# A change to a kernel

A Trainium2 kernel in raw Bass. Each change is traced through the code before it is run; then its result is given, and at the end why.

## The inputs

From the reference program:

~~~python
D_MODEL = 1024
BATCH = 1
SEQ = 1024
DEPTH = 1
D_MIX = D_MODEL
SB_HEADS = 8
SB_HEAD_DIM = 64
SB_WIDTH = SB_HEADS * SB_HEAD_DIM
GLA_HEADS = 4
GLA_DK = 64
GLA_DV = 128
GLA_KW = GLA_HEADS * GLA_DK
GLA_VW = GLA_HEADS * GLA_DV
GLA_GATE_RANK = 16
GLA_GATE_TAU = 16.0
GLA_CHUNK = 64
Q_BLOCK = 128
D_IN = 3 * SB_WIDTH + 2 * GLA_KW + 2 * GLA_VW + GLA_GATE_RANK
N_GROUPS = 4
EXPERTS_PER_GROUP = 8
N_EXPERTS = N_GROUPS * EXPERTS_PER_GROUP
TOP_K = 2
D_FF_EXPERT = 512
MOE_BLOCK = 128
RMS_EPS = 1e-6
kernel_name = "hymba_stickbreak_gla_hiermoe"
_drawn_inputs = setup_inputs
def setup_inputs(seed: int = 0) -> dict:
    key = jax.random.key(seed)
    ks = jax.random.split(key, 16)
    f32 = jnp.float32
    nrm = lambda k, shape, s: jax.random.normal(k, shape, f32) * s
    return {
        "x": nrm(ks[0], (BATCH, SEQ, D_MODEL), 1.0),
        "ln1_g": 1.0 + nrm(ks[1], (DEPTH, D_MODEL), 0.02),
        "w_in": nrm(ks[2], (DEPTH, D_MODEL, D_IN), D_MODEL ** -0.5),
        "gla_gate_w2": nrm(ks[3], (DEPTH, GLA_GATE_RANK, GLA_KW), GLA_GATE_RANK ** -0.5),
        "gla_gate_b": nrm(ks[4], (DEPTH, GLA_KW), 0.1),
        "gla_norm_g": 1.0 + nrm(ks[5], (DEPTH, GLA_VW), 0.02),
        "w_out": nrm(ks[6], (DEPTH, D_MIX, D_MODEL), D_MIX ** -0.5),
        "ln2_g": 1.0 + nrm(ks[7], (DEPTH, D_MODEL), 0.02),
        "w_group": nrm(ks[8], (DEPTH, D_MODEL, N_GROUPS), D_MODEL ** -0.5),
        "b_group": nrm(ks[9], (DEPTH, N_GROUPS), 0.01),
        "w_expert": nrm(ks[10], (DEPTH, D_MODEL, N_EXPERTS), D_MODEL ** -0.5),
        "b_expert": nrm(ks[11], (DEPTH, N_EXPERTS), 0.01),
        "exp_w_gate": nrm(ks[12], (DEPTH, N_EXPERTS, D_MODEL, D_FF_EXPERT), D_MODEL ** -0.5),
        "exp_w_up": nrm(ks[13], (DEPTH, N_EXPERTS, D_MODEL, D_FF_EXPERT), D_MODEL ** -0.5),
        "exp_w_down": nrm(ks[14], (DEPTH, N_EXPERTS, D_FF_EXPERT, D_MODEL), D_FF_EXPERT ** -0.5),
        "ln_f_g": 1.0 + nrm(ks[15], (D_MODEL,), 0.02),
    }
def setup_inputs(seed=0):
    import zlib
    import numpy as np
    out = dict(_drawn_inputs(seed))
    spreads = {}
    factors = {'gla_norm_g': 3.27, 'b_group': 17.548, 'b_expert': 11.849, 'ln_f_g': 8.171, 'ln2_g': 3.125}
    for name, (base, spread) in spreads.items():
        noise = np.random.default_rng([zlib.crc32(name.encode()), seed]).standard_normal(out[name].shape)
        drawn = base * np.exp(spread * noise) if base else spread * noise
        out[name] = __import__('jax').numpy.asarray(drawn.astype(out[name].dtype))
    for name, factor in factors.items():
        out[name] = (out[name] * factor).astype(out[name].dtype)
    return out
~~~

## The kernel

This version passes the check below. Parts that the changes do not touch are left out, as marked.

~~~python
from contextlib import ExitStack
import numpy as np
import concourse.bass as bass
from concourse import mybir
F32 = mybir.dt.float32
F32R = mybir.dt.float32r
I32 = mybir.dt.int32
U32 = mybir.dt.uint32
ALU = mybir.AluOpType
ACT = mybir.ActivationFunctionType
X = mybir.AxisListType.X
P = 128
T = 1024
D = 1024
NT = T // P
KD = D // P
HALF = 512
NH = T // HALF
SB_HEADS, SB_DIM = 8, 64
SB_PAIRS = SB_HEADS // 2
SB_W = SB_HEADS * SB_DIM
GLA_HEADS, DK, DV = 4, 64, 128
GLA_PAIRS = GLA_HEADS // 2
KW, VW = GLA_HEADS * DK, GLA_HEADS * DV
RANK = 16
TAU = 16.0
D_IN = 3 * SB_W + 2 * KW + 2 * VW + RANK
COL_SB_Q, COL_SB_K, COL_SB_V = 0, SB_W, 2 * SB_W
COL_G_Q = 3 * SB_W
COL_G_K = COL_G_Q + KW
COL_G_V = COL_G_K + KW
COL_G_R = COL_G_V + VW
# ... lines 33 to 39 stand in the diff
EXPERTS = GROUPS * PER_GROUP
LOGITS = GROUPS + EXPERTS
FF = 512
KF = FF // P
CAP = 96
MAX_BLOCKS = EXPERTS + 2 * T // (CAP + 1)
MAX_HALVES = (MAX_BLOCKS + 1) // 2
EPS = 1e-6
SCALE = SB_DIM ** -0.5
# ... lines 49 to 54 left out
        self.eng, self.sem, self.at, self.n = eng, sem, 0, 0
# ... lines 56 to 73 left out
def _build(nc, ctx, a):
# ... lines 75 to 77 left out
    def sem(name, c=None):
        handle = nc.alloc_semaphore(name=name)
        if passing[0]:
            front_sems.append(handle)
        return handle
# ... lines 83 to 86 left out
    ps = ctx.enter_context(nc.psum_tensor("ps", [P, 8, HALF], F32))
# ... lines 88 to 91 left out
    ident = sb("ident", [P, P])
    ones = sb("ones", [P, P])
    eps_t = sb("eps_t", [P, 1])
# ... lines 95 to 99 left out
    V = Chain(nc.vector, chain_v)
    G = Chain(nc.gpsimd, chain_g)
    A = Chain(nc.scalar, chain_a)
# ... lines 103 to 114 left out
        cat = sb("cat", [P, KD, T], F32, c0)
# ... lines 116 to 149 left out
def bank(k, i, n=HALF, p=P):
    return k["ps"][0:p, i, 0:n]
def norm_and_turn(k, c, h_hi, h_lo, xn, w):
    nc, sb, sem, a, ident, ones, V, A = (k[n] for n in ("nc", "sb", "sem", "a", "ident", "ones", "V", "A"))
    w_raw, w_first, w_hi, w_lo, whi_done, wlo_done, projd = (w[n] for n in ("raw", "first", "hi", "lo", "hi_done", "lo_done", "projd"))
    xt = sb("xt", [P, NT, D], F32, c)
    squares = sb("squares", [P, D], F32, c)
# ... lines 157 to 163 left out
    rms_done, xn_done = sem("rms_done", c), sem("xn_done", c)
    turned, hi_done, lo_done = sem("turned", c), sem("hi_done", c), sem("lo_done", c)
# ... lines 166 to 251 left out
def project(pe, k, w_hi, w_lo, h_hi, h_lo, half, out):
    cols = slice(half * HALF, (half + 1) * HALF)
    n = 0
    for kd in range(KD):
        for w, h in ((w_hi, h_hi), (w_hi, h_lo), (w_lo, h_hi)):
            mm = pe.matmul(out, w[:, kd, :], h[:, kd, cols], start=(n == 0), stop=(n == 3 * KD - 1))
            n += 1
    return mm
def stick_breaking(k, c, h_hi, h_lo, cat, w):
    nc, sb, sem, ps, a, ident = (k[n] for n in ("nc", "sb", "sem", "ps", "a", "ident"))
    w_raw, w_hi, w_lo, w_in_s, hi_done, lo_done, projd = (w[n] for n in ("raw", "hi", "lo", "in", "hi_done", "lo_done", "projd"))
    q_f, k_f, v_f = w["q"], w["k"], w["v"]
# ... lines 264 to 267 left out
    never, eye = (sb(n, [P, P], F32R, c) for n in ("never", "eye"))
# ... lines 269 to 272 left out
     pv_done, cat_done, one, mask_made, blank_w2) = (sem(n, c) for n in names)
    w_dram = a["w_in"][0].rearrange("(k p) c -> p k c", p=P)
    BANK_TURN, BANK_O, BANK_P = 4, 6, 7
    order = (*range(1, NT, 2), *range(NT - 2, -1, -2))
    STEPS = SB_PAIRS * NT
# ... lines 278 to 303 left out
    with nc.Block() as block:
# ... lines 305 to 325 left out
            def split_hi(t):
                p, j = divmod(t, 3)
                if p == 0:
                    act.wait_ge(w["first"][j], 16)
                else:
                    act.wait_ge(w_in_s[j], 16 * p)
                if t >= 2:
                    act.wait_ge(projd, 2 * t - 2)
                act.activation(w_hi[:, t % 2], w_raw[:, j], ACT.Copy).then_inc(hi_done, 1)
            def evict(n):
                p, m = divmod(n, 6)
                j, hf = divmod(m, 2)
                act.wait_ge(projd, n + 1)
                src = bank(k, BANK_O + n % 2 if p == 0 else BANK_P)
                dst = (q_f[:, p % 2], k_f[:, p % 2], v_f[:])[j]
                scale = DK ** -0.5 if p == SB_PAIRS and j == 0 else 1.0
                if p < SB_PAIRS and j < 2:
                    dst = (q_hi, k_hi)[j][:, p % 2]
                dst = dst[:, hf * HALF:(hf + 1) * HALF]
                act.activation(dst, src, ACT.Copy, scale=scale).then_inc(qkv_done, 1)
# ... lines 346 to 416 left out
            def split_lo(t):
                dve.wait_ge(hi_done, t + 1)
                dve.tensor_tensor(w_lo[:, t % 2], w_raw[:, t % 3], w_hi[:, t % 2].bitcast(F32), ALU.subtract)\
                   .then_inc(lo_done, 1)
# ... lines 421 to 474 left out
        def _(pe):
# ... lines 476 to 492 left out
            def z(g):
                p, i = g // NT, block_of(g)
                for n, (s, e) in enumerate(chunks(g)):
# ... lines 496 to 500 left out
                    for m, (q_, k_) in enumerate(((q_hi, k_hi), (q_hi, k_lo), (q_lo, k_hi))):
                        for h in range(2):
                            rows = slice(SB_DIM * h, SB_DIM * (h + 1))
# ... lines 504 to 511 left out
            def turn_v(p):
                pe.wait_ge(qkv_done, 6 * p + 6)
                for m in range(2):
                    r = turns["v", p] + m
                    if r >= 2:
                        pe.wait_ge(copied, r - 1)
                    for q in range(4):
                        mm = pe.transpose(ps[:, BANK_TURN + r % 2, q * P:(q + 1) * P],
                                          v_f[:, (4 * m + q) * P:(4 * m + q + 1) * P], ident[:])
                    mm.then_inc(turned, 1)
# ... lines 522 to 533 left out
            def values(g):
                p, i = g // NT, block_of(g)
                pe.wait_ge(copied, turns[g] + len(parts(g)))
                if g >= 1:
                    pe.wait_ge(cat_done, g)
# ... lines 539 to 565 left out
def linear_attention(k, c, h_hi, h_lo, cat, w, wo):
    nc, sb, sem, ps, a, ident, ones, V, A, G = (
        k[n] for n in ("nc", "sb", "sem", "ps", "a", "ident", "ones", "V", "A", "G"))
    w_raw, w_hi, w_lo, w_in_s, hi_done, lo_done, projd = (w[n] for n in ("raw", "hi", "lo", "in", "hi_done", "lo_done", "projd"))
    q_f, k_f, low = w["q"], w["k"], w["v"]
    wo_raw, wo_hi, wo_lo, wo_in, wohi, wolo = wo
    b_all = sb("b_all", [P, 2, T], F32, c)
    vT = sb("vT", [P, 2, T], F32, c)
    v = sb("gv", [P, NT, 2 * DV], F32, c)
    e = sb("e", [P, 2, T], F32, c)
    ql = sb("ql", [P, 2, NT, P // 2], F32, c)
    kl = sb("kl", [P, 2, T], F32, c)
    s_all = sb("s_all", [P, 2, NT, P], F32, c)
    k_dec = sb("k_dec", [P, NT, P], F32, c)
    e_last = sb("e_last", [P, NT], F32, c)
# ... lines 581 to 606 stand in the diff
        @block.sync
        def _(sp):
# ... lines 609 to 619 stand in the diff
            pool.memset(kl[:], 0.0).then_inc(made, 1)
            G.step(pool.memset(masks[:], 1.0))
            for l in range(LEVELS):
                n = 1 << l
# ... lines 624 to 631 left out
                    m = masks[:, l, :]
                G.step(pool.affine_select(out=m, in_=m, compare_op=ALU.is_ge, fill=0.0, base=0,
                                          pattern=lo, channel_multiplier=1))
                G.step(pool.affine_select(out=m, in_=m, compare_op=ALU.is_ge, fill=0.0, base=n - 1,
# ... lines 636 to 648 stand in the diff
                act.wait_ge(w_in_s[t % 3], 16 * (t // 3))
                act.wait_ge(projd, 2 * t - 2)
                act.activation(w_hi[:, t % 2], w_raw[:, t % 3], ACT.Copy).then_inc(hi_done, 1)
            def evict(n):
                t, hf = first + n // 2, n % 2
                act.wait_ge(projd, 2 * first + n + 1)
                src, cols = bank(k, half_bank(n)), slice(hf * HALF, (hf + 1) * HALF)
                if t < R0:
                    act.activation(vT[:, t - V0, cols], src, ACT.Copy).then_inc(out_done, 1)
                elif t < Q1:
                    act.activation(gate_place(0, t - R0)[:, cols], src, ACT.Sigmoid).then_inc(out_done, 1)
                elif t == Q1:
# ... lines 661 to 705 stand in the diff
                act.wait_ge(wo_in[kd], 16)
                act.activation(wo_hi[kd], wo_raw[kd], ACT.Copy).then_inc(wohi, 1)
            act.wait_ge(x_done, 4)
            A.step(act.activation(e[:], b_all[:], ACT.Abs))
            A.step(act.activation(e[:], e[:], ACT.Exp, scale=-1.0))
            act.activation(e[:], e[:], ACT.Ln, bias=1.0).then_inc(ln_done, 1)
            evict(0)
            evict(1)
            split_hi(first + 2)
# ... lines 715 to 769 stand in the diff
                dve.wait_ge(hi_done, t + 1)
                dve.tensor_tensor(w_lo[:, t % 2], w_raw[:, t % 3], w_hi[:, t % 2].bitcast(F32), ALU.subtract)\
                   .then_inc(lo_done, 1)
            def gate_0(n):
                t, hf = first + n // 2, n % 2
# ... lines 775 to 822 stand in the diff
                    else:
                        dve.wait_ge(state_done, (NT - 1) * p + t)
# ... lines 825 to 878 stand in the diff
                dve.wait_ge(small, 48)
                dve.tensor_scalar(b_all[:, pr, hf * HALF:(hf + 1) * HALF], bank(k, n), gb[:, pr:pr + 1], None,
                                  ALU.add).then_inc(x_done, 1)
            dve.wait_ge(x_done, 4)
            dve.wait_ge(ln_done, 1)
            V.step(dve.scalar_tensor_tensor(e[:], b_all[:], 0.0, e[:], ALU.min, ALU.subtract))
            for pr in range(2):
                for t in range(NT):
                    x = e[:, pr, t * P:(t + 1) * P]
                    V.mark(dve.tensor_tensor_scan(b_all[:, pr, t * P:(t + 1) * P], x, x, 0.0, ALU.add, ALU.bypass))
                if pr == 0:
                    split_lo(first + 2)
            V.join()
            to_tile_end(0)
# ... lines 893 to 939 stand in the diff
            def project(n):
                t, hf = first + n // 2, n % 2
                if hf == 0:
                    pe.wait_ge(lo_done, t + 1)
                if n in (4, 5):
                    pe.wait_ge(out_done, n - 3)
# ... lines 946 to 952 stand in the diff
                x = 0
                for kd in range(KD):
                    for w_, h in ((w_hi, h_hi), (w_hi, h_lo), (w_lo, h_hi)):
                        mm = pe.matmul(out, w_[:, t % 2, kd, :], h[:, kd, cols], start=(x == 0), stop=(x == 3 * KD - 1))
# ... lines 957 to 1033 stand in the diff
                pr, hf = divmod(n, 2)
                pe.matmul(bank(k, n), w2[:, pr * P:(pr + 1) * P], low[:, hf * HALF:(hf + 1) * HALF],
                          start=True, stop=True).then_inc(u_done, 1)
            for n in range(5):
                project(n)
            turn_v(0)
            project(5)
            diagonal(0)
            turn_k(0)
# ... lines 1043 to 1072 stand in the diff
                for kd in range(SB_PAIRS):
                    for m, (x_, w_) in enumerate(((w_hi, wo_hi), (w_lo, wo_hi), (w_hi, wo_lo))):
                        pe.matmul(bank(k, hf), x_[:, 0, kd, :], w_[kd][:, hf * HALF:(hf + 1) * HALF],
                                  start=(kd == 0 and m == 0), stop=False)
def expert_tiles(k, c, cat, raw, high, lower):
    sb, sem, a = k["sb"], k["sem"], k["a"]
# ... lines 1079 to 1094 left out
def gather_rows(pool, k, x_g, who, gathered, j):
    pool.indirect_dma_start(x_g[0:CAP, j, :], None, k["h2_dram"][:, :],
                            bass.IndirectOffsetOnAxis(ap=who[j][0:CAP, 0:1], axis=0),
                            bounds_check=T - 1, oob_is_err=False).then_inc(gathered[j], 16)
def mix_and_route(k, c, out_c, cat, cat_parts, tiles, wo, retire):
    nc, sb, sem, ps, a, ident, ones, V, G = (k[n] for n in ("nc", "sb", "sem", "ps", "a", "ident", "ones", "V", "G"))
# ... lines 1101 to 1103 left out
    halves = sb("halves", [P, 2], I32, out_c)
# ... lines 1105 to 1122 left out
    rows = sb("rows", [P, NT, 2, 4], F32, c)
# ... lines 1124 to 1130 left out
    before = sb("before", [P, P], F32, c)
# ... lines 1132 to 1153 left out
        sem(n) for n in names)
# ... lines 1155 to 1242 left out
            def powers(n):
                t0, t1 = batches[n]
                m = t1 - t0
                act.wait_ge(need_exp, 2 * n + 1)
                act.activation(e4[:, 0:m], t4[:, 0:m], ACT.Exp).then_inc(expd, 1)
                if n == 1:
                    split(w_g, g_hi, g_in, ghi, 0)
                act.wait_ge(need_exp, 2 * n + 2)
                act.activation(e2[:, t0:t1], less[:, t0:t1], ACT.Exp).then_inc(expd, 1)
            def split(tile, hi, landed, done, m):
                act.wait_ge(landed[m], 16)
                act.activation(hi[:, 4 * m:4 * m + 4], tile[:, 4 * m:4 * m + 4], ACT.Copy).then_inc(done, 1)
# ... lines 1255 to 1489 left out
    nc, sb, sem, ps, ident, G = (k[n] for n in ("nc", "sb", "sem", "ps", "ident", "G"))
    block_e, block_row, halves = tables
# ... lines 1492 to 1637 left out
            def evict(b, j, i):
                act.wait_ge(d_used, 2 * b + 2)
                act.wait_ge(where_made, 2 * b + 2)
                act.wait_ge(scattered[j], 16 * i + 16)
                act.activation(y[j][0:CAP, :], ps[0:CAP, 2:4, :].rearrange("p b n -> p (b n)"), ACT.Copy,
                               scale=weight[j][0:CAP, 0:1]).then_inc(y_done, 1)
# ... lines 1644 to 1813 left out
    nc, sb, sem, ps, a, ident = (k[n] for n in ("nc", "sb", "sem", "ps", "a", "ident"))
# ... lines 1815 to 1819 left out
    sum1, added, summed, ssd, rmsd, invd, od, stored = (
        sem(f"c_{n}") for n in ("sum1", "added", "summed", "ss", "rms", "inv", "out", "stored"))
# ... lines 1822 to 1856 left out
            def sums(t):
                dve.wait_ge(loads[t], 32)
                dve.tensor_tensor(ya[:, t], ya[:, t], yb[:, t], ALU.add).then_inc(sum1, 1)
                dve.wait_ge(sum1, t // 2 + 1)
                dve.wait_ge(x1_in[t // 4], 16)
                dve.tensor_tensor(x1[:, t], x1[:, t], ya[:, t], ALU.add).then_inc(added, 1)
# ... lines 1863 to 1902 left out
~~~

## The check

Each version is built for the chip and then run in the instruction-level simulator with its race detector on. The run must end, and the outputs must be finite and agree with the reference within bounds. A version can fail by a data race, a semaphore race, a deadlock, NaN or inf, wrong values, a read of memory that it has not written, or a refusal by the build. The simulator fills memory that was never written with NaN and refuses most reads of bytes that still belong to an earlier tile.

## Change 1, to the kernel above

~~~diff
--- before.py
+++ after.py
@@ -33,7 +33,7 @@
 COL_LR = D_IN - P
 TILE_COLS = [x * P + col for x in range(SB_PAIRS) for col in (COL_SB_Q, COL_SB_K, COL_SB_V)]
 TILE_COLS += [COL_G_Q, COL_G_K, COL_LR, COL_G_V, COL_G_V + P, COL_G_R, COL_G_R + P]
-TILE_COLS += [COL_G_Q + P, COL_G_K + P, COL_G_R + 2 * P, COL_G_R + 3 * P, COL_G_V + 2 * P, COL_G_V + 3 * P]
+TILE_COLS += [COL_G_Q + P, COL_G_K + P, COL_G_V + 2 * P, COL_G_V + 3 * P, COL_G_R + 2 * P, COL_G_R + 3 * P]
 GLA_FIRST = 3 * SB_PAIRS + 3
 LEVELS = 7
 GROUPS, PER_GROUP = 4, 8
@@ -581,26 +581,28 @@
     masks = sb("masks", [P, LEVELS, P // 2], F32, c)
     w2, gb, gn, small = (w[n] for n in ("w2", "gb", "gn", "small"))
     spare = sb("spare", [P, 1], F32, c)
-    names = "g_made g_out g_rdone g_vturn g_v g_decay g_dec_e g_dec g_kturn g_kdec g_dif g_exp g_ql g_kl g_diag g_lev " \
-            "g_pred g_upd g_state g_o g_sq g_sum g_rms g_cat g_u g_x g_ln g_gated g_cathi g_catlo".split()
+    names = "g_made g_out g_rdone g_vturn g_v g_decay g_dec_e g_dec g_kturn g_kdec g_dif g_exp g_ql g_kl g_diag g_own " \
+            "g_lev g_pred g_upd g_state g_o g_sq g_sig g_sum g_rms g_cat g_u g_x g_ln g_gated g_cathi g_catlo".split()
     (made, out_done, r_done, vturn, v_done, decay, dec_e, dec, kturn, kdec_done, dif, exp_done, ql_done, kl_done,
-     diag_done, lev_done, pred_done, upd, state_done, o_ready, sq_done, summed, rms_done, cat_done, u_done, x_done,
-     ln_done, gated, cathi, catlo) = (sem(n) for n in names)
+     diag_done, own_done, lev_done, pred_done, upd, state_done, o_ready, sq_done, sig_done, summed, rms_done, cat_done,
+     u_done, x_done, ln_done, gated, cathi, catlo) = (sem(n) for n in names)
     w_dram = a["w_in"][0].rearrange("(k p) c -> p k c", p=P)
-    PREDS = 4 + 2 * LEVELS
-    BANK_K, BANK_U = 6, 6
+    STEPS = GLA_PAIRS * LEVELS
     first = GLA_FIRST
-    V0, R0, Q1, K1, R1, V1 = first, first + 2, first + 4, first + 5, first + 6, first + 8
+    V0, R0, Q1, K1, V1, R1 = first, first + 2, first + 4, first + 5, first + 6, first + 8
     LAST = first + 10
-    HALVES = 2 * (LAST - first)
     def half_bank(n):
-        return 4 + n % 4 if n < 4 else 4 + n % 2 if n < 8 else n % 2 if n < 16 else 6 + n % 2
+        return 4 + n % 4 if n < 4 else 4 + n % 2 if n < 8 or n in (14, 15) else n % 2
+    def turn_bank(p, n):
+        return (2 if p else 6) + n
     def halves(ap, l):
         return ap.rearrange("p (b two n) -> p b two n", two=2, n=1 << l)
     def tile_halves(ap, l):
         return ap.rearrange("p (t b two n) -> p t b two n", t=NT, two=2, n=1 << l)
     def sum_banks(p, h):
-        return ps[:, 4 + 2 * h * p:6 + 2 * h * p, :]
+        return ps[:, 4 * p + 2 * h:4 * p + 2 * h + 2, :]
+    def norm_place(p, h):
+        return kl[:, h] if p else b_all[:, 0] if h else low
     def gate_place(p, h):
         return cat[:, SB_PAIRS + 2 * p + h]
     with nc.Block() as block:
@@ -609,11 +611,20 @@
             for t in range(first + 2, LAST):
                 sp.wait_ge(lo_done, t - 2)
                 sp.dma_start(w_raw[:, t % 3], w_dram[:, :, TILE_COLS[t]:TILE_COLS[t] + P]).then_inc(w_in_s[t % 3], 16)
-            sp.wait_ge(projd, 2 * LAST)
+            sp.wait_ge(lo_done, LAST)
             for kd in range(KD):
+                if kd == 3:
+                    sp.wait_ge(cat_done, 2)
+                if kd == 4:
+                    sp.wait_ge(ql_done, LEVELS)
+                    sp.wait_ge(kl_done, LEVELS)
+                    sp.wait_ge(own_done, 4)
+                    sp.wait_ge(dec, 2)
                 if kd == 6:
-                    sp.wait_ge(ql_done, GLA_PAIRS * LEVELS)
-                    sp.wait_ge(kl_done, GLA_PAIRS * LEVELS)
+                    sp.wait_ge(ql_done, STEPS)
+                    sp.wait_ge(kl_done, STEPS)
+                    sp.wait_ge(own_done, 8)
+                    sp.wait_ge(dec, 4)
                 sp.dma_start(wo_raw[kd], a["w_out"][0, kd * P:(kd + 1) * P, :]).then_inc(wo_in[kd], 16)
         @block.gpsimd
         def _(pool):
@@ -636,13 +647,15 @@
                                           pattern=hi, channel_multiplier=-1))
             pool.memset(s_all[:], 0.0).then_inc(made, 1)
             pool.wait_ge(made, 2)
-            for p in range(GLA_PAIRS):
-                for l in range(LEVELS):
-                    pool.wait_ge(exp_done, LEVELS * p + l + 1)
-                    if p or l >= 2:
-                        pool.wait_ge(lev_done, LEVELS * p + max(l - 1, 0))
-                    pool.tensor_tensor(halves(kl[:, l % 2], l)[:, :, 0, :], halves(k_f[:, p], l)[:, :, 0, :],
-                                       halves(e[:, l % 2], l)[:, :, 0, :], ALU.mult).then_inc(kl_done, 1)
+            for g in range(STEPS):
+                p, l = divmod(g, LEVELS)
+                pool.wait_ge(exp_done, g + 1)
+                if g >= 2:
+                    pool.wait_ge(lev_done, g - 1)
+                if g == LEVELS:
+                    pool.wait_ge(out_done, 12)
+                pool.tensor_tensor(halves(kl[:, g % 2], l)[:, :, 0, :], halves(k_f[:, p], l)[:, :, 0, :],
+                                   halves(e[:, g % 2], l)[:, :, 0, :], ALU.mult).then_inc(kl_done, 1)
         @block.scalar
         def _(act):
             def split_hi(t):
@@ -661,45 +674,48 @@
                     act.activation(q_f[:, 1, cols], src, ACT.Copy, scale=DK ** -0.5).then_inc(out_done, 1)
                 elif t == K1:
                     act.activation(k_f[:, 1, cols], src, ACT.Copy).then_inc(out_done, 1)
-                elif t < V1:
+                elif t < R1:
+                    act.activation(gate_place(1, t - V1)[:, cols], src, ACT.Copy).then_inc(out_done, 1)
+                else:
+                    act.wait_ge(vturn, 8)
                     act.activation(gate_place(1, t - R1)[:, cols], src, ACT.Copy).then_inc(out_done, 1)
-                else:
-                    act.wait_ge(o_ready, NT)
-                    act.activation(vT[:, t - V1, cols], src, ACT.Copy).then_inc(out_done, 1)
-            def decays(p):
-                act.wait_ge(decay, p + 1)
-                if p:
-                    act.wait_ge(state_done, p * (NT - 1))
-                act.activation(e[:, 0], b_all[:, p], ACT.Exp, scale=1.0 / TAU).then_inc(dec_e, 1)
+            def decays_0():
+                act.wait_ge(decay, 1)
+                act.activation(e[:, 0], b_all[:, 0], ACT.Exp, scale=1.0 / TAU).then_inc(dec_e, 1)
                 act.activation(e[:, 1], e[:, 1], ACT.Exp, scale=1.0 / TAU).then_inc(dec_e, 1)
-                act.activation(e_last[:], b_all[:, p, P - 1:T:P], ACT.Exp, scale=1.0 / TAU).then_inc(dec_e, 1)
-            def powers(p, l):
-                act.wait_ge(dif, 2 * (LEVELS * p + l) + 2)
-                act.activation(e[:, l % 2], e[:, l % 2], ACT.Exp, scale=1.0 / TAU).then_inc(exp_done, 1)
-            def gates_1():
-                for h, l in enumerate((LEVELS - 2, LEVELS - 1)):
-                    act.wait_ge(ql_done, l + 1)
-                    act.wait_ge(kl_done, l + 1)
-                    act.wait_ge(out_done, R1 * 2 - 2 * first + 2 * h + 2)
-                    act.activation(e[:, l % 2], gate_place(1, h), ACT.Sigmoid).then_inc(sq_done, 1)
+                act.activation(e_last[:], b_all[:, 0, P - 1:T:P], ACT.Exp, scale=1.0 / TAU).then_inc(dec_e, 1)
+            def decays_1():
+                act.wait_ge(o_ready, 1)
+                act.activation(vT[:, 0], b_all[:, 1], ACT.Exp, scale=1.0 / TAU).then_inc(dec_e, 1)
+                act.wait_ge(decay, 2)
+                act.activation(vT[:, 1], vT[:, 1], ACT.Exp, scale=1.0 / TAU).then_inc(dec_e, 1)
+                act.wait_ge(state_done, NT - 1)
+                act.activation(e_last[:], b_all[:, 1, P - 1:T:P], ACT.Exp, scale=1.0 / TAU).then_inc(dec_e, 1)
+            def powers(g):
+                act.wait_ge(dif, 2 * g + 2)
+                act.activation(e[:, g % 2], e[:, g % 2], ACT.Exp, scale=1.0 / TAU).then_inc(exp_done, 1)
+            def sigmoids_1():
+                act.wait_ge(cat_done, 2)
+                act.wait_ge(out_done, 20)
+                act.wait_ge(dif, 2 * STEPS)
+                for h in range(2):
+                    act.activation(b_all[:, h], gate_place(1, h), ACT.Sigmoid).then_inc(sig_done, 1)
             def squares(p, h):
-                act.wait_ge(o_ready, NT * (p + 1))
+                act.wait_ge(o_ready, p + 1)
                 if h:
                     act.wait_ge(gated, 2 * p + 1)
-                if p == 0:
-                    act.wait_ge(r_done, 6)
-                else:
-                    act.wait_ge(ql_done, 2 * LEVELS)
-                    act.wait_ge(kl_done, 2 * LEVELS)
+                if p:
+                    act.wait_ge(ql_done, STEPS)
+                    act.wait_ge(kl_done, STEPS)
                 o = ps[:, 2 * h:2 * h + 2, :].rearrange("p b n -> p (b n)")
-                act.activation(e[:, h], o, ACT.Square).then_inc(sq_done, 1)
+                act.activation(e[:, h] if p else norm_place(0, h), o, ACT.Square).then_inc(sq_done, 1)
             def logs(p, h):
                 act.wait_ge(summed, 2 * p + h + 1)
                 s = sum_banks(p, h).rearrange("p b n -> p (b n)")
-                act.activation(kl[:, h], s, ACT.Ln, bias=k["eps_t"][:], scale=1.0 / DV).then_inc(ln_done, 1)
+                act.activation(norm_place(p, h), s, ACT.Ln, bias=k["eps_t"][:], scale=1.0 / DV).then_inc(ln_done, 1)
             def roots(p, h):
                 act.wait_ge(ln_done, 2 + 2 * p + h)
-                act.activation(kl[:, h], kl[:, h], ACT.Exp, scale=-0.5).then_inc(rms_done, 1)
+                act.activation(norm_place(p, h), norm_place(p, h), ACT.Exp, scale=-0.5).then_inc(rms_done, 1)
             def table_of(function):
                 A.step(act.activation(spare[:], ones[:, 0:1], function))
             def split_wo(kd):
@@ -715,55 +731,65 @@
             evict(2)
             evict(3)
             split_hi(first + 3)
-            decays(0)
+            decays_0()
             evict(4)
             evict(5)
             split_hi(first + 4)
-            powers(0, 0)
-            powers(0, 1)
+            powers(0)
+            powers(1)
             evict(6)
             evict(7)
             split_hi(first + 5)
-            for l in range(2, LEVELS):
-                powers(0, l)
-                evict(8 + l - 2)
-                if l % 2:
-                    split_hi(first + 6 + l // 2 - 1)
+            powers(2)
+            evict(8)
+            powers(3)
+            evict(9)
+            split_hi(first + 6)
+            powers(4)
+            evict(10)
+            powers(5)
+            evict(11)
+            split_hi(first + 7)
+            powers(6)
+            evict(12)
+            powers(7)
             evict(13)
             split_hi(first + 8)
+            powers(8)
+            squares(0, 0)
+            squares(0, 1)
             evict(14)
+            logs(0, 0)
+            logs(0, 1)
             evict(15)
+            roots(0, 0)
+            roots(0, 1)
             split_hi(first + 9)
-            gates_1()
-            for h in range(2):
-                squares(0, h)
+            powers(9)
+            decays_1()
             evict(16)
-            logs(0, 0)
+            powers(10)
             evict(17)
-            logs(0, 1)
-            for h in range(2):
-                roots(0, h)
+            powers(11)
             evict(18)
+            powers(12)
+            powers(13)
             evict(19)
-            decays(1)
-            powers(1, 0)
-            powers(1, 1)
-            for l in range(2, LEVELS):
-                powers(1, l)
-                if 3 <= l:
-                    split_wo(2 * (l - 3))
-                if 3 <= l < 6:
-                    split_wo(2 * (l - 3) + 1)
             act.wait_ge(projd, 2 * LAST)
+            for kd in range(SB_PAIRS):
+                split_wo(kd)
             act.activation(w_hi[:, 0, 0:SB_PAIRS], cat[:, 0:SB_PAIRS, 0:P], ACT.Copy).then_inc(cathi, 1)
+            sigmoids_1()
+            for kd in range(SB_PAIRS, KD - 1):
+                split_wo(kd)
             table_of(ACT.Ln)
-            for h in range(2):
-                squares(1, h)
-            split_wo(7)
-            for h in range(2):
-                logs(1, h)
-            for h in range(2):
-                roots(1, h)
+            squares(1, 0)
+            squares(1, 1)
+            split_wo(KD - 1)
+            logs(1, 0)
+            logs(1, 1)
+            roots(1, 0)
+            roots(1, 1)
         @block.vector
         def _(dve):
             def split_lo(t):
@@ -775,48 +801,61 @@
                 place = gate_place(0, t - R0)[:, hf * HALF:(hf + 1) * HALF]
                 dve.wait_ge(out_done, n + 1)
                 dve.tensor_tensor(place, bank(k, half_bank(n)), place, ALU.mult).then_inc(r_done, 1)
+            def gate_1(h):
+                dve.wait_ge(sig_done, h + 1)
+                dve.tensor_tensor(gate_place(1, h), gate_place(1, h), b_all[:, h], ALU.mult).then_inc(r_done, 1)
             def take_v(p):
+                if p:
+                    dve.wait_ge(o_ready, p)
                 for n in range(4):
                     dve.wait_ge(vturn, 4 * p + n + 1)
-                    dve.tensor_copy(v[:, 2 * n:2 * n + 2, :].rearrange("p t n -> p (t n)"), bank(k, n)).then_inc(v_done, 1)
-            def exponents(p, l):
-                bl, el = halves(b_all[:, p], l), halves(e[:, l % 2], l)
+                    dve.tensor_copy(v[:, 2 * n:2 * n + 2, :].rearrange("p t n -> p (t n)"),
+                                    bank(k, 2 + n % 2 if p else n)).then_inc(v_done, 1)
+            def exponents(g):
+                p, l = divmod(g, LEVELS)
+                bl, el = halves(b_all[:, p], l), halves(e[:, g % 2], l)
                 n, nb = 1 << l, T >> (l + 1)
                 ref = bl[:, :, 0, n - 1:n].to_broadcast([P, nb, n])
-                if l >= 2:
-                    dve.wait_ge(ql_done, LEVELS * p + l - 1)
-                    dve.wait_ge(kl_done, LEVELS * p + l - 1)
+                if g >= 2:
+                    dve.wait_ge(ql_done, g - 1)
+                    dve.wait_ge(kl_done, g - 1)
                 dve.tensor_tensor(el[:, :, 0, :], ref, bl[:, :, 0, :], ALU.subtract).then_inc(dif, 1)
                 dve.tensor_tensor(el[:, :, 1, :], bl[:, :, 1, :], ref, ALU.subtract).then_inc(dif, 1)
             def to_tile_end(p):
                 bt = b_all[:, p].rearrange("p (t n) -> p t n", n=P)
-                dve.tensor_tensor(e[:, 1].rearrange("p (t n) -> p t n", n=P), bt[:, :, P - 1:P].to_broadcast([P, NT, P]),
+                to = vT[:, 1] if p else e[:, 1]
+                if p:
+                    dve.wait_ge(kturn, 2)
+                dve.tensor_tensor(to.rearrange("p (t n) -> p t n", n=P), bt[:, :, P - 1:P].to_broadcast([P, NT, P]),
                                   bt, ALU.subtract).then_inc(decay, 1)
             def decayed(p):
                 dve.wait_ge(dec_e, 3 * p + 2)
                 dve.wait_ge(vturn, 4 * p + 4)
-                dve.tensor_tensor(vT[:, 1], k_f[:, p], e[:, 1], ALU.mult).then_inc(dec, 1)
-                dve.tensor_tensor(vT[:, 0], q_f[:, p], e[:, 0], ALU.mult).then_inc(dec, 1)
+                from_start, to_end = (vT[:, 0], vT[:, 1]) if p else (e[:, 0], e[:, 1])
+                dve.tensor_tensor(vT[:, 1], k_f[:, p], to_end, ALU.mult).then_inc(dec, 1)
+                dve.tensor_tensor(vT[:, 0], q_f[:, p], from_start, ALU.mult).then_inc(dec, 1)
                 dve.wait_ge(dec, 2 * p + 2)
             def take_k(p):
                 for n in range(2):
                     dve.wait_ge(kturn, 2 * p + n + 1)
                     if p:
-                        dve.wait_ge(o_ready, NT * p)
-                    dve.tensor_copy(k_dec[:, 4 * n:4 * n + 4, :].rearrange("p t n -> p (t n)"), bank(k, BANK_K + n))\
+                        dve.wait_ge(o_ready, p)
+                    dve.tensor_copy(k_dec[:, 4 * n:4 * n + 4, :].rearrange("p t n -> p (t n)"), bank(k, turn_bank(p, n)))\
                        .then_inc(kdec_done, 1)
-            def diagonal(p):
-                dve.wait_ge(diag_done, p + 1)
+            def own_terms(p, h):
+                dve.wait_ge(diag_done, 2 * p + h + 1)
                 if p:
-                    dve.wait_ge(o_ready, NT * p)
+                    dve.wait_ge(o_ready, p)
+                    dve.wait_ge(pred_done, 2 * (LEVELS + 2 + h))
                 eye = ident[:].bitcast(I32).unsqueeze(1).to_broadcast([P, 4, P])
-                for n in range(4):
-                    dve.copy_predicated(s_all[:, n // 2, 4 * (n % 2):4 * (n % 2) + 4, :], eye,
-                                        bank(k, n).rearrange("p (t n) -> p t n", n=P)).then_inc(pred_done, 1)
+                for n in range(2):
+                    dve.copy_predicated(s_all[:, h, 4 * n:4 * n + 4, :], eye,
+                                        bank(k, (2 if p else 2 * h) + n).rearrange("p (t n) -> p t n", n=P))\
+                       .then_inc(own_done, 1)
             def states(p):
                 dve.wait_ge(dec_e, 3 * p + 3)
                 for t in range(NT - 1):
-                    new = ps[:, BANK_U + t // 4, (t % 4) * P:(t % 4 + 1) * P]
+                    new = ps[:, turn_bank(p, t // 4), (t % 4) * P:(t % 4 + 1) * P]
                     dve.wait_ge(upd, 2 * p + 1 + t // 4)
                     if t == 0:
                         ins = dve.tensor_copy(k_dec[:, 0, :], new)
@@ -825,54 +864,48 @@
                         ins = dve.scalar_tensor_tensor(k_dec[:, t, :], k_dec[:, t - 1, :], e_last[:, t:t + 1], new,
                                                        ALU.mult, ALU.add)
                     ins.then_inc(state_done, 1)
-            def queries(p, l):
-                dve.wait_ge(exp_done, LEVELS * p + l + 1)
-                if p or l >= 2:
-                    dve.wait_ge(lev_done, LEVELS * p + max(l - 1, 0))
-                dve.tensor_tensor(ql[:, l % 2].rearrange("p t (b n) -> p t b n", n=1 << l),
+            def queries(g):
+                p, l = divmod(g, LEVELS)
+                dve.wait_ge(exp_done, g + 1)
+                if g >= 2:
+                    dve.wait_ge(lev_done, g - 1)
+                if g == LEVELS:
+                    dve.wait_ge(out_done, 10)
+                dve.tensor_tensor(ql[:, g % 2].rearrange("p t (b n) -> p t b n", n=1 << l),
                                   tile_halves(q_f[:, p], l)[:, :, :, 1, :],
-                                  tile_halves(e[:, l % 2], l)[:, :, :, 1, :], ALU.mult).then_inc(ql_done, 1)
-            def place_level(p, l):
+                                  tile_halves(e[:, g % 2], l)[:, :, :, 1, :], ALU.mult).then_inc(ql_done, 1)
+            def place_level(g):
+                p, l = divmod(g, LEVELS)
                 n, nb = 1 << l, P >> (l + 1)
-                dve.wait_ge(lev_done, LEVELS * p + l + 1)
-                dve.wait_ge(pred_done, PREDS * p + 4 + 2 * l)
+                dve.wait_ge(lev_done, g + 1)
+                dve.wait_ge(pred_done, 2 * g)
+                dve.wait_ge(own_done, 4 if g < LEVELS + 2 else 6 if g == LEVELS + 2 else 8)
+                if p:
+                    dve.wait_ge(o_ready, p)
                 for h in range(2):
                     dst = halves(s_all[:, h].rearrange("p t n -> p (t n)"), l)[:, :, 1, :]
                     dst = dst.rearrange("p (q b) n -> p q b n", q=NT)
                     msk = masks[:, l, :].bitcast(I32).rearrange("p (b n) -> p b n", n=n).unsqueeze(1)\
                         .to_broadcast([P, NT, nb, n])
-                    src = bank(k, 4 + 2 * (l % 2) + h).rearrange("p (q b n) -> p q b n", q=NT, n=n)
+                    src = bank(k, 4 + 2 * (g % 2) + h).rearrange("p (q b n) -> p q b n", q=NT, n=n)
                     dve.copy_predicated(dst, msk, src).then_inc(pred_done, 1)
-            def gates_1():
-                for h, l in enumerate((LEVELS - 2, LEVELS - 1)):
-                    dve.wait_ge(sq_done, h + 1)
-                    dve.tensor_tensor(gate_place(1, h), gate_place(1, h), e[:, l % 2], ALU.mult).then_inc(r_done, 1)
             def gate_out(p):
-                dve.wait_ge(o_ready, NT * (p + 1))
+                dve.wait_ge(r_done, 4 + 2 * p)
+                dve.wait_ge(o_ready, p + 1)
                 for h in (1, 0):
                     o = ps[:, 2 * h:2 * h + 2, :].rearrange("p b n -> p (b n)")
                     if h == 0:
-                        dve.wait_ge(sq_done, 2 * p + 3)
+                        dve.wait_ge(sq_done, 2 * p + 1)
                     dve.scalar_tensor_tensor(gate_place(p, h), o, gn[:, 2 * p + h:2 * p + h + 1], gate_place(p, h),
                                              ALU.mult, ALU.mult).then_inc(gated, 1)
             def normed(p):
                 dve.wait_ge(gated, 2 * p + 2)
                 for h in range(2):
                     dve.wait_ge(rms_done, 2 * p + h + 1)
-                    dve.tensor_tensor(gate_place(p, h), gate_place(p, h), kl[:, h], ALU.mult).then_inc(cat_done, 1)
+                    dve.tensor_tensor(gate_place(p, h), gate_place(p, h), norm_place(p, h), ALU.mult).then_inc(cat_done, 1)
             def split_wo(kd):
                 dve.wait_ge(wohi, kd + 1)
                 dve.tensor_tensor(wo_lo[kd], wo_raw[kd], wo_hi[kd].bitcast(F32), ALU.subtract).then_inc(wolo, 1)
-            def levels(p):
-                place_level(p, 0)
-                for l in range(3, LEVELS + 2):
-                    if l < LEVELS:
-                        exponents(p, l)
-                    if l <= LEVELS:
-                        queries(p, l - 1)
-                    place_level(p, l - 2)
-                    if p == 0 and l in (3, 5, 7):
-                        split_lo(first + 6 + l // 2 - 1)
             for n in range(4):
                 pr, hf = divmod(n, 2)
                 dve.wait_ge(u_done, n + 1)
@@ -893,47 +926,84 @@
             split_lo(first + 3)
             take_v(0)
             decayed(0)
-            exponents(0, 0)
-            exponents(0, 1)
+            exponents(0)
+            exponents(1)
             gate_0(4)
             gate_0(5)
             dve.wait_ge(made, 2)
             take_k(0)
-            diagonal(0)
+            own_terms(0, 0)
+            own_terms(0, 1)
             split_lo(first + 4)
-            queries(0, 0)
+            queries(0)
             gate_0(6)
-            exponents(0, 2)
+            exponents(2)
             gate_0(7)
             states(0)
-            queries(0, 1)
+            queries(1)
             split_lo(first + 5)
-            levels(0)
+            place_level(0)
+            exponents(3)
+            queries(2)
+            place_level(1)
+            split_lo(first + 6)
+            exponents(4)
+            queries(3)
+            place_level(2)
+            exponents(5)
+            queries(4)
+            place_level(3)
+            split_lo(first + 7)
+            exponents(6)
+            queries(5)
+            place_level(4)
+            exponents(7)
+            queries(6)
+            place_level(5)
+            exponents(8)
+            queries(7)
+            place_level(6)
+            split_lo(first + 8)
+            to_tile_end(1)
+            queries(8)
+            gate_out(0)
+            exponents(9)
+            place_level(7)
+            take_v(1)
+            normed(0)
             split_lo(first + 9)
-            gates_1()
-            dve.wait_ge(r_done, 6)
-            gate_out(0)
-            normed(0)
-            dve.wait_ge(cat_done, 2)
-            to_tile_end(1)
-            take_v(1)
             decayed(1)
-            exponents(1, 0)
-            exponents(1, 1)
+            exponents(10)
+            queries(9)
+            place_level(8)
+            own_terms(1, 0)
+            exponents(11)
+            queries(10)
+            place_level(9)
+            own_terms(1, 1)
+            exponents(12)
+            queries(11)
             take_k(1)
-            diagonal(1)
-            queries(1, 0)
-            exponents(1, 2)
+            place_level(10)
+            exponents(13)
+            queries(12)
             states(1)
-            queries(1, 1)
-            levels(1)
-            for kd in range(KD - 1):
+            place_level(11)
+            queries(13)
+            for kd in range(2):
+                split_wo(kd)
+            place_level(12)
+            place_level(13)
+            for kd in range(2, SB_PAIRS):
                 split_wo(kd)
             dve.wait_ge(cathi, 1)
             dve.tensor_tensor(w_lo[:, 0, 0:SB_PAIRS], cat[:, 0:SB_PAIRS, 0:P], w_hi[:, 0, 0:SB_PAIRS].bitcast(F32),
                               ALU.subtract).then_inc(catlo, 1)
+            gate_1(0)
+            gate_1(1)
             gate_out(1)
-            split_wo(KD - 1)
+            for kd in range(SB_PAIRS, KD):
+                split_wo(kd)
             normed(1)
         @block.tensor
         def _(pe):
@@ -946,7 +1016,11 @@
                 elif n in (6, 7):
                     pe.wait_ge(r_done, n - 5)
                 elif n in (8, 9):
-                    pe.wait_ge(pred_done, 4)
+                    pe.wait_ge(own_done, n - 6)
+                elif n in (14, 15):
+                    pe.wait_ge(pred_done, 14)
+                elif n in (16, 17):
+                    pe.wait_ge(ln_done, 2)
                 elif n >= 8:
                     pe.wait_ge(out_done, n - 1)
                 out, cols = bank(k, half_bank(n)), slice(hf * HALF, (hf + 1) * HALF)
@@ -957,77 +1031,98 @@
                         x += 1
                 mm.then_inc(projd, 1)
             def turn_v(p):
-                pe.wait_ge(out_done, 4 if p == 0 else HALVES)
-                if p == 0:
+                pe.wait_ge(out_done, 16 if p else 4)
+                if p:
+                    pe.wait_ge(ln_done, 3)
+                else:
                     pe.wait_ge(x_done, 4)
-                else:
-                    pe.wait_ge(cat_done, 2)
                 for n in range(4):
+                    if p and n >= 2:
+                        pe.wait_ge(v_done, 4 * p + n - 1)
                     for m in range(4):
                         t, h = 2 * n + m // 2, m % 2
-                        mm = pe.transpose(ps[:, n, m * P:(m + 1) * P], vT[:, h, t * P:(t + 1) * P], ident[:])
+                        src = gate_place(1, h) if p else vT[:, h]
+                        mm = pe.transpose(ps[:, 2 + n % 2 if p else n, m * P:(m + 1) * P], src[:, t * P:(t + 1) * P],
+                                          ident[:])
                     mm.then_inc(vturn, 1)
             def diagonal(p):
-                pe.wait_ge(v_done, 4 * p + 4)
+                pe.wait_ge(v_done, 4)
                 for t in range(NT):
                     for h in range(2):
                         rows = slice(DK * h, DK * (h + 1))
                         mm = pe.matmul(ps[:, 2 * h + t // 4, (t % 4) * P:(t % 4 + 1) * P], k_f[rows, p, t * P:(t + 1) * P],
                                        q_f[rows, p, t * P:(t + 1) * P], start=True, stop=True)
+                mm.then_inc(diag_done, 2)
+            def diagonal_of(p, h):
+                if h == 0:
+                    pe.wait_ge(v_done, 8)
+                else:
+                    pe.wait_ge(own_done, 6)
+                rows = slice(DK * h, DK * (h + 1))
+                for t in range(NT):
+                    mm = pe.matmul(ps[:, 2 + t // 4, (t % 4) * P:(t % 4 + 1) * P], k_f[rows, p, t * P:(t + 1) * P],
+                                   q_f[rows, p, t * P:(t + 1) * P], start=True, stop=True)
                 mm.then_inc(diag_done, 1)
             def turn_k(p):
                 pe.wait_ge(dec, 2 * p + 1)
-                pe.wait_ge(out_done, 4 if p == 0 else HALVES)
+                if p:
+                    pe.wait_ge(own_done, 8)
+                else:
+                    pe.wait_ge(out_done, 4)
                 for n in range(2):
                     for m in range(4):
-                        mm = pe.transpose(ps[:, BANK_K + n, m * P:(m + 1) * P], vT[:, 1, (4 * n + m) * P:(4 * n + m + 1) * P],
-                                          ident[:])
+                        mm = pe.transpose(ps[:, turn_bank(p, n), m * P:(m + 1) * P],
+                                          vT[:, 1, (4 * n + m) * P:(4 * n + m + 1) * P], ident[:])
                     mm.then_inc(kturn, 1)
             def updates(p):
                 pe.wait_ge(kdec_done, 2 * p + 2)
                 for t in range(NT - 1):
                     for h in range(2):
                         rows = slice(DK * h, DK * (h + 1))
-                        mm = pe.matmul(ps[rows, BANK_U + t // 4, (t % 4) * P:(t % 4 + 1) * P], k_dec[:, t, rows],
+                        mm = pe.matmul(ps[rows, turn_bank(p, t // 4), (t % 4) * P:(t % 4 + 1) * P], k_dec[:, t, rows],
                                        v[:, t, h * DV:(h + 1) * DV], start=True, stop=True)
                     if t in (3, NT - 2):
                         mm.then_inc(upd, 1)
-            def level(p, l):
-                pe.wait_ge(ql_done, LEVELS * p + l + 1)
-                pe.wait_ge(kl_done, LEVELS * p + l + 1)
-                if l == 0:
+            def level(g):
+                pe.wait_ge(ql_done, g + 1)
+                pe.wait_ge(kl_done, g + 1)
+                if g == 0:
                     pe.wait_ge(r_done, 4)
-                elif l == 1:
-                    pe.wait_ge(state_done, (NT - 1) * (p + 1))
+                elif g == 1:
+                    pe.wait_ge(state_done, NT - 1)
                 else:
-                    pe.wait_ge(pred_done, PREDS * p + 4 + 2 * (l - 1))
+                    pe.wait_ge(pred_done, 2 * (g - 1))
+                if g == LEVELS + 1:
+                    pe.wait_ge(out_done, 16)
                 for t in range(NT):
                     for h in range(2):
                         rows = slice(DK * h, DK * (h + 1))
-                        mm = pe.matmul(ps[:, 4 + 2 * (l % 2) + h, t * (P // 2):(t + 1) * (P // 2)],
-                                       kl[rows, l % 2, t * P:(t + 1) * P], ql[rows, l % 2, t, :], start=True, stop=True)
+                        mm = pe.matmul(ps[:, 4 + 2 * (g % 2) + h, t * (P // 2):(t + 1) * (P // 2)],
+                                       kl[rows, g % 2, t * P:(t + 1) * P], ql[rows, g % 2, t, :], start=True, stop=True)
                 mm.then_inc(lev_done, 1)
             def outputs(p):
-                pe.wait_ge(pred_done, PREDS * (p + 1))
-                if p == 0:
-                    pe.wait_ge(out_done, 16)
+                pe.wait_ge(pred_done, 2 * LEVELS * (p + 1))
+                pe.wait_ge(own_done, 4 * (p + 1))
+                pe.wait_ge(state_done, (NT - 1) * (p + 1))
                 pe.wait_ge(dec, 2 * p + 2)
-                for t in range(NT):
+                for h in (1, 0):
+                    if h == 0:
+                        pe.wait_ge(out_done, 20 if p else 14)
+                    for t in range(NT):
+                        pe.matmul(ps[:, 2 * h + t // 4, (t % 4) * P:(t % 4 + 1) * P], v[:, t, h * DV:(h + 1) * DV],
+                                  s_all[:, h, t, :], start=(t % 4 == 0), stop=False)
+                for t in range(1, NT):
                     for h in range(2):
-                        pe.matmul(ps[:, 2 * h + t // 4, (t % 4) * P:(t % 4 + 1) * P], v[:, t, h * DV:(h + 1) * DV],
-                                  s_all[:, h, t, :], start=True, stop=(t == 0))
-                    for h in range(2 if t else 0):
                         rows = slice(DK * h, DK * (h + 1))
                         mm = pe.matmul(ps[:, 2 * h + t // 4, (t % 4) * P:(t % 4 + 1) * P], k_dec[rows, t - 1, :],
-                                       vT[rows, 0, t * P:(t + 1) * P], start=False, stop=True)
-                    if t:
-                        mm.then_inc(o_ready, 2 if t == 1 else 1)
+                                       vT[rows, 0, t * P:(t + 1) * P], start=False, stop=(t % 4 == 3))
+                mm.then_inc(o_ready, 1)
             def sums(p, h):
-                pe.wait_ge(sq_done, 2 + 2 * p + h + 1)
-                if h and not p:
-                    pe.wait_ge(ln_done, 2)
+                pe.wait_ge(gated, 2 * p + 2)
+                pe.wait_ge(sq_done, 2 * p + h + 1)
+                src = e[:, h] if p else norm_place(0, h)
                 for hf in range(2):
-                    mm = pe.matmul(sum_banks(p, h)[:, hf, :], ones[:], e[:, h, hf * HALF:(hf + 1) * HALF], start=True, stop=True)
+                    mm = pe.matmul(sum_banks(p, h)[:, hf, :], ones[:], src[:, hf * HALF:(hf + 1) * HALF], start=True, stop=True)
                 mm.then_inc(summed, 1)
             pe.wait_ge(small, 48)
             for n in range(4):
@@ -1043,30 +1138,36 @@
             project(6)
             project(7)
             updates(0)
-            level(0, 0)
-            for l in range(1, LEVELS):
-                project(8 + l - 1)
-                level(0, l)
+            level(0)
+            for g in range(1, 6):
+                project(7 + g)
+                level(g)
+            level(6)
+            project(13)
+            outputs(0)
             project(14)
+            for h in range(2):
+                sums(0, h)
             project(15)
-            outputs(0)
+            level(7)
+            turn_v(1)
             project(16)
-            sums(0, 0)
+            level(8)
+            diagonal_of(1, 0)
             project(17)
-            sums(0, 1)
+            level(9)
+            diagonal_of(1, 1)
             project(18)
+            turn_k(1)
+            level(10)
+            updates(1)
+            level(11)
             project(19)
-            turn_v(1)
-            diagonal(1)
-            turn_k(1)
-            updates(1)
-            for l in range(LEVELS):
-                level(1, l)
+            level(12)
+            level(13)
             outputs(1)
             for h in range(2):
                 sums(1, h)
-            pe.wait_ge(gated, 4)
-            pe.wait_ge(sq_done, 6)
             pe.wait_ge(catlo, 1)
             pe.wait_ge(wolo, SB_PAIRS)
             for hf in range(2):
~~~

### Trace

1. Hunks in order.
 - TILE_COLS: the last V tiles now come before the last R tiles.
 - Names and maps: new semaphores `g_own` and `g_sig`; new `half_bank`, `turn_bank`, `sum_banks`, `norm_place`; V1 and R1 swapped.
 - SP: w_out loads wait on `lo_done`, `cat_done`, `ql_done`, `kl_done`, `own_done`, `dec`.
 - Pool: one loop over g = 0..13.
 - ACT: pair-1 V staged in `gate_place(1,h)`; `decays_1`, `sigmoids_1`, norms in `low`, `b_all[:,0]`, `kl`; new order.
 - DVE: `own_terms`, `gate_1`, pair-1 work interleaved with pair 0.
 - PE: bank reuse 0-3 and 4-7, `diagonal_of`, `outputs` with one start per bank, new order.

2. Tile numbering. With `first`=15, V1 = first+6 and R1 = first+8, so n=12..15 are V and n=16..19 are R. TILE_COLS[first+6..9] is V+2P, V+3P, R+2P, R+3P, which agrees. `evict(n)` still increments `out_done` once, so `out_done`=n+1 after it. The waits 10, 12, 16, 20 then name the end of q1, k1, v1 and r1.

3. Project banks. n=8,9 use banks 0,1 and wait `own_done` 2 and 3; `own_terms(0,0)` reads exactly banks 0,1 and makes two increments, so 2 suffices. n=10..13 wait `out_done` n-1, the eviction two back. n=14,15 use 4,5 and wait `pred_done` 14, which is `place_level(6)`, the last reader of banks 4,5. n=16,17 use 0,1 and wait `ln_done` 2: one from the first Ln, one from `logs(0,0)`, the reader of banks 0,1. n=18,19 wait for evictions 16,17. Each reuse has its reader named.

4. Level banks. g even uses 4,5 and g odd 6,7. `level(g)` waits `pred_done` 2(g-1), the placing of g-2. g=8 also follows projections 14,15 in 4,5, and `if g == LEVELS + 1: pe.wait_ge(out_done, 16)` covers them. g=7 goes to 6,7, last read by `place_level(5)`, count 12.

5. Banks 2,3 for pair 1: sums(0,1), then `turn_v(1)` behind `ln_done` 3, which is `logs(0,1)`. Its n=2 waits `v_done` 5 and n=3 waits 6, the copies of the same banks. `diagonal_of(1,0)` waits `v_done` 8, `diagonal_of(1,1)` waits `own_done` 6, `turn_k(1)` waits 8, `updates(1)` waits `kdec_done` 4, and `outputs(1)` waits `state_done` 14. The chain has no gap.

6. Does dropping `start=True` per slice break the sums in `outputs`? For bank 0, t=0 starts and clears the bits of the whole bank; t=1..3 find their columns clear and overwrite. The second loop then adds for t=1..7 where the bits are set; t=0 has no state term. The Trainium skill's PSUM page states this bit rule for exactly such groups. The two K=64 row halves write different banks (0,1 against 2,3). The values are right.

7. Reads of the output banks. `gate_out` reads 2,3 while `squares(p,0)` reads 0,1; then DVE waits `sq_done` 2p+1 and ACT waits `gated` 2p+1, and they swap. `sums(p,h)` waits `gated` 2p+2 and `sq_done` 2p+h+1 before overwriting; for p=1 its banks 4-7 were released by `pred_done` 28 in `outputs(1)`. The removed PE waits `gated` 4 and `sq_done` 6 are replaced by those in `sums(1,h)`.

8. Scratch lifetimes.
 - `b_all[:,0]` is overwritten by `squares(0,1)` after `o_ready` 1. That implies `pred_done` 14, hence all seven pair-0 exponents. `sigmoids_1` rewrites it after `cat_done` 2 and `dif` 28.
 - `low` was read by the u matmuls, earlier on the PE queue than `outputs(0)`; MATMULs complete in program order.
 - `vT[:,1]` is rewritten by `to_tile_end(1)` after `kturn` 2; `vT[:,0]` after `o_ready` 1. `decayed(1)` works in place after `dec_e` 5.
 - `e_last` waits `state_done` 7, the end of pair 0's states.

9. `s_all`: `place_level(7)` needs `o_ready` 1, so pair 0's output has read it. Its `own_done` limits 4, 6 (g=9), 8 match the DVE order place 8, own(1,0), place 9, own(1,1). `own_terms(1,h)` asks `pred_done` 18 and 20, the counts after places 8 and 9.

10. `gate_place(1,h)` holds V until `turn_v(1)`; R evictions wait `vturn` 8. DVE's `take_v(1)` waits `o_ready` 1 before replacing `v`.

11. Deadlock, first part. `powers(7)` needs `exponents(7)`, which needs `ql_done` and `kl_done` 6, both ahead of it. `split_lo(first+8)` needs `split_hi` after `evict(13)`, whose project 13 follows `level(6)`; that needs only `pred_done` 10. `gate_out(0)` needs `squares(0,0)`, after `powers(8)`, whose exponents precede. `evict(14)` needs project 14, right after `outputs(0)`. No cycle.

12. Deadlock, pair 1. `turn_v(1)` needs `v_done` 5 while DVE stands in `take_v(1)`: it copies as banks arrive. `normed(0)` needs roots, behind `evict(15)`; project 15 precedes `turn_v(1)`. `queries(10)` needs `powers(10)` behind `evict(16)`, project 16 needing `lo_done` first+9, already given. `take_k(1)` needs `turn_k(1)` behind project 18, whose `split_lo(first+9)` is earlier. `states(1)` needs `updates(1)`, after `level(10)`. DVE's `split_wo(0)` needs ACT past `evict(19)`; project 19 follows `level(11)`, which needs `pred_done` 20. All earlier items.

13. Tail. ACT's `split_wo(3)` needs `cat_done` 2, already given. `split_wo(6)` needs `ql_done` 14 and `own_done` 8, made before DVE's `split_wo(0)`. `squares(1,1)` needs `gated` 3, which follows `gate_1` and `sig_done`; no ACT item behind it is needed. PE's `wolo` 4 is met before `gate_1`.

14. W_out buffers. The placement of `wo_raw`, `wo_hi`, `wo_lo` is left out. The waits cover w_raw (`lo_done` LAST), `low` (`cat_done` 2), and q_f and k_f per pair; ACT waits `projd` 2*LAST before the first split.

15. Is `norm_place(0,0)`, returning bare `low`, a legal operand? Elsewhere the tensor is sliced (`low[:, ...]`, `v_f[:]`). Whether `w["v"]` is a tensor or already a view, and whether a bare tensor is taken, stands in lines left out; this stays open as a refusal risk. The size [P, T] fits, since halves of 512 are written to it.

16. Weighing. No race, cycle or wrong value follows from the printed lines. The riskiest new access is the reuse of banks 2,3 by `turn_v(1)`, closed by `pe.wait_ge(ln_done, 3)` and the `v_done` waits. The open point is the bare `low` operand, then the unseen placement. A pass is expected.

Verdict before the run: it passes the check (chance of passing: 77 in 100).

### Result

The version passed the check. It also gave the right result on a Trainium2 chip.

## Why change 1 passed

A near version failed with a data race:

~~~text
RaceCondition: Single-core race (core 0)
READ(cat) without proper synchronization with prior op WRITE(cat) which is Activation instruction #330, but this READ is only synchronized with Activation instructions through #329.
Prior Instruction I-3583 : ACT Activation wait:S[g_vturn]>=8 out=[dt.float32@cat_set+7168:[[8192, 128], [1, 512]]] in=[dt.float32@ps_set:[[4096, 128], [1, 512]], 0, 1, 0] func=ActivationFunctionType.Copy  update:S[g_out]++1
Current Instruction I-3603 : ACT Activation out=[dt.float32@b_all_set+1024:[[2048, 128], [1, 1024]]] in=[dt.float32@cat_set+7168:[[8192, 128], [1, 1024]], 0, 1, 0] func=ActivationFunctionType.Sigmoid  update:S[g_sig]++1
~~~

From that version to this one:

~~~diff
--- before.py
+++ after.py
@@ -697,4 +697,6 @@
             def sigmoids_1():
                 act.wait_ge(cat_done, 2)
+                act.wait_ge(out_done, 20)
+                act.wait_ge(dif, 2 * STEPS)
                 for h in range(2):
                     act.activation(b_all[:, h], gate_place(1, h), ACT.Sigmoid).then_inc(sig_done, 1)
~~~

The easiest place to break is `sigmoids_1`. ScalarE reads `gate_place(1, h)`, which ScalarE itself filled in `evict(16)` to `evict(19)`. Issue order on one queue is not completion, and `act.wait_ge(out_done, 20)` closes this: `evict(19)` makes the twentieth `out_done` increment.

The near version lacks that line. I-3603 reads 1024 elements at `cat` offset 7168 (slot 7, `gate_place(1, 1)`). I-3583 writes the first 512 of them, which is `evict(18)`.

The remaining waits reach no further than just before it. `projd` at `2 * LAST` covers project 19, which waits `out_done` 18, so `evict(17)`. `dif` 28 in `powers(13)` leads through `ql_done` 12 to `powers(11)`, issued just before `evict(18)`. That fits "only synchronized with Activation instructions through #329".

The message gives the checker's rule, that a same-engine read needs a synchronised write. The Trainium skill supports it for a ScalarE accumulator read as the next `scale`.

The other added wait, `dif` at `2 * STEPS`, protects `b_all[:, 1]` from overwriting while exponents read it. `powers(13)`, earlier on the same queue, already waits for 28, so the message pins only the `out_done` line. The near version on a chip: not run.

The trace in hindsight. The forecast was right. One step is too narrow: step 11 says that `level(6)` "needs only `pred_done` 10", but it also waits for `ql_done` 7 and `kl_done` 7; `queries(6)` and the Pool loop make these without needing project 13, so its conclusion stands. Steps 3 to 7, on bank reuse and the single start per bank, and steps 11 to 13, on the waits between engines, carry the pass; their counts recompute.

The trace has a gap. Step 8 credits `sigmoids_1` only with "`cat_done` 2 and `dif` 28", and step 10 treats `gate_place(1,h)` only up to the R evictions. Neither asks what orders `evict(16)` to `evict(19)` before the sigmoid read on the same engine, which is the near version's race and is closed by `out_done` 20.

Step 15's doubt about the bare `low` operand is settled: the build accepted it. Step 14 rested on the left-out placement of the `wo` buffers; the pass shows no conflict there.

To carry over. When a change makes an engine read back a buffer that its own earlier instructions filled, find the wait that counts the last of those writes, here `out_done` 20; waits through other engines may reach only an earlier instruction.
